# A change to a kernel

A Trainium2 kernel in Tile. Each change is traced through the code before it is run; then its result is given, and at the end why.

## The inputs

From the reference program:

~~~python
D_MODEL = 4096
BATCH = 1
SEQ = 256
DEPTH = 1
DEC_BATCH = 8
DEC_SEQ = 1
PAST_LEN = 2048
PAGE_SIZE = 128
HEAD_DIM = 128
A_HEADS = (3 * D_MODEL) // (8 * HEAD_DIM)
A_KV_HEADS = A_HEADS // 3
A_GROUP = A_HEADS // A_KV_HEADS
A_WIDTH = A_HEADS * HEAD_DIM
A_KV_WIDTH = A_KV_HEADS * HEAD_DIM
WINDOW = 128
ATTN_BLOCK = 128
M_WIDTH = (3 * D_MODEL) // 8
M_HEADS = 6
M_DV = M_WIDTH // M_HEADS
M_DK = M_DV // 2
M_QK_WIDTH = M_HEADS * M_DK
M_CHUNK = 64
C_WIDTH = D_MODEL // 4
C_GROUPS = 8
C_GROUP_WIDTH = C_WIDTH // C_GROUPS
C_CHUNK = 128
D_MIX = A_WIDTH + M_WIDTH + C_WIDTH
IN_SPLITS = (A_WIDTH, A_KV_WIDTH, A_KV_WIDTH, A_WIDTH,
             M_QK_WIDTH, M_QK_WIDTH, M_WIDTH, M_HEADS, M_HEADS, M_WIDTH, M_WIDTH,
             C_WIDTH, C_WIDTH, C_WIDTH)
D_IN = 2 * A_WIDTH + 2 * A_KV_WIDTH + 2 * M_QK_WIDTH + 3 * M_WIDTH + 2 * M_HEADS + 3 * C_WIDTH
EPS = 1e-6
kernel_name = 'hymba_swa_mlstm_chunkmlp_step'
F32 = jnp.float32
~~~

The reference program's inputs, by name, type and shape:

~~~text
x_prompt: float32 [1, 256, 4096]
x_sample: float32 [8, 1, 4096]
cache_win_k: float32 [1, 8, 128, 4, 128]
cache_win_v: float32 [1, 8, 128, 4, 128]
state_mlstm_C: float32 [1, 8, 6, 128, 256]
state_mlstm_n: float32 [1, 8, 6, 128]
state_mlstm_m: float32 [1, 8, 6]
norm_gain: float32 [1, 4096]
w_in: float32 [1, 4096, 13324]
b_if: float32 [1, 2, 6]
attn_sinks: float32 [1, 12]
m_head_gain: float32 [1, 1536]
c_ln_gain: float32 [1, 1024]
c_ln_bias: float32 [1, 1024]
c_w_s: float32 [1, 8, 128, 128]
c_b_s: float32 [1, 8, 128]
w_out: float32 [1, 4096, 4096]
final_gain: float32 [4096]
~~~

## The kernel

This version passes the check below. Parts that the changes do not touch are left out, as marked.

~~~python
import math
from collections import deque
import numpy as np
import concourse.bass as bass
import concourse.tile as tile
from concourse import mybir
from concourse.bass_isa import ReduceOp
F32 = mybir.dt.float32
F32R = mybir.dt.float32r
AF = mybir.ActivationFunctionType
ALU = mybir.AluOpType
AX = mybir.AxisListType
PSUM = bass.MemoryType.PSUM
DRAM = bass.MemoryType.DRAM
P = 128
D = 4096
KT = D // P
TP = 256
TS = 8
T = TP + TS
AH, AKV = 12, 4
MH, DK, DV = 6, 128, 256
CG = 8
EPS = 1e-6
ISQ = 128.0 ** -0.5
NEG = -1.0e30
SLOPES = [2.0 ** (-8.0 * (h + 1) / AH) for h in range(AH)]
O_AQ, O_AK, O_AV, O_AZ = 0, 1536, 2048, 2560
O_MQ, O_MK, O_MV, O_MI, O_MF, O_MO, O_MZ = 4096, 4864, 5632, 7168, 7174, 7180, 8716
O_CU, O_CV, O_CZ = 10252, 11276, 12300
S_M, S_A, S_C = 0, 12, 24
def _groups():
    gr = []
    def quads(tag, o, n):
        for i in range(n):
            gr.append([(tag, 4 * i + j, o + P * (4 * i + j)) for j in range(4)])
# ... lines 37 to 48 left out
    quads("cv", O_CV, 2)
    return gr
GROUPS = _groups()
TABLES = {AF.Exp: "exp", AF.Sqrt: "sqrt", AF.Sigmoid: "sig", AF.Gelu: "gelu", AF.Ln: "ln"}
NG = len(GROUPS)
NGO = 8
KK = 2
NMX = 3
NWARM = 9
LAG = 6.0
NCH = KT // KK
ROW = 320
XOFF = 0
PAD0, PAD1 = 32, 24
SM = {}
def _small_cols():
    off = 0
    for name, n in (("ng", 32), ("fg", 32), ("mhg", 12), ("cg", 8), ("cb", 8), ("slope", 1),
                    ("sinkc", 1), ("sinkr", 12), ("bi", 1), ("bf", 1), ("m0", 8),
                    ("sel", 38), ("id", 128), ("base", 384), ("bases", 128)):
        SM[name] = (off, n)
        off += n
    return off
NSM = _small_cols()
def body(tc, xt, wi, wg, wo, sm, kc, vc, c0, wst, w00, bs, cgain, cbias,
# ... lines 74 to 76 left out
    with ExitStack() as ctx:
        cp = ctx.enter_context(tc.tile_pool(name="const", bufs=1))
        wp = ctx.enter_context(tc.tile_pool(name="wp", bufs=3))
        hp = ctx.enter_context(tc.tile_pool(name="hp", bufs=1))
        dp = ctx.enter_context(tc.tile_pool(name="dp", bufs=1, space=DRAM))
        pm = ctx.enter_context(tc.tile_pool(name="pm", bufs=8 - 1 - NMX, space=PSUM))
        px = ctx.enter_context(tc.tile_pool(name="px", bufs=NMX, space=PSUM))
        pn = ctx.enter_context(tc.tile_pool(name="pn", bufs=1, space=PSUM))
        ctx.enter_context(tc.manual_schedule())
        class Phase:
            def __init__(self, name):
                self.name, self.n, self.cm = name, 0, None
            def switch(self):
                self.close()
                self.cm = tc.tile_pool(name=f"{self.name}{self.n}", bufs=1)
                self.pool = self.cm.__enter__()
                self.n += 1
            def close(self):
                if self.cm is not None:
                    self.cm.__exit__(None, None, None)
                    self.cm = None
            def tile(self, *a, **k):
                return self.pool.tile(*a, **k)
        ph = Phase("ph")
        ph.switch()
        keep = Phase("keep")
        cp.tile([P, PAD0], F32, name="pad0")
        xh = cp.tile([P, KT, ROW], F32R, name="xh")[:, :, XOFF:XOFF + T]
        xl = cp.tile([P, KT, ROW], F32R, name="xl")[:, :, XOFF:XOFF + T]
        yb = cp.tile([P, KT, T], F32, name="yb")
        sms = cp.tile([P, NSM], F32, name="sms")
        ones = cp.tile([P, P], F32, name="ones")
        epsc = cp.tile([P, 2], F32, name="epsc")
        epsc2 = cp.tile([P, 1], F32, name="epsc2")
        rstd = cp.tile([P, T], F32, name="rstd")
        cp.tile([P, PAD1], F32, name="pad1")
        acc = cp.tile([P, KK, T], F32, name="acc")
        def sc(name, i=0, n=None, rows=slice(None)):
            o, w = SM[name]
            return sms[rows, o + i:o + i + (1 if n is None else n)]
        ident = sms[:, SM["id"][0]:SM["id"][0] + P]
        base = sms[:, SM["base"][0]:SM["base"][0] + 384]
        bases = sms[:, SM["bases"][0]:SM["bases"][0] + P]
        def tr(out, in_):
            n = in_.shape[0]
            PE.transpose(out, in_, ident[:n, :n])
        def tt(eng, out, a, b, op):
            eng.tensor_tensor(out, a, b, op)
        clk = {"V": 0.0, "A": 0.0, "G": 0.0, "P": 0.0}
        cur = [None]
        table = [None]
        def size(ap):
            n = 1
            for d in ap.shape[1:]:
                n *= d
            return n
        class Eng:
            def __init__(self, eng, key, fixed, per):
                self.e, self.k, self.f, self.p = eng, key, fixed, per
            def __getattr__(self, name):
                fn = getattr(self.e, name)
                def call(*a, **k):
                    out = a[0] if a else k["out"]
                    if name == "dma_start":
                        cost = 0.1
                    elif name == "reciprocal":
                        cost = self.f + 0.0083 * size(out)
                    elif name in ("matmul", "transpose"):
                        n = size(out)
                        if name == "transpose":
                            cost = 0.11
                        elif out.shape[0] <= 32:
                            cost = 0.128
                        elif a[1].dtype == F32R:
                            cost = 0.113
                        else:
                            cost = max(0.43 if n < 96 else 0.0, 0.0017 * n)
                    else:
                        cost = self.f + self.p * max(size(out), size(a[1]) if len(a) > 1 and hasattr(a[1], "shape") else 0)
                    if k.get("accum_out") is not None:
                        cost += 0.1
                    if name == "activation":
                        ts = TABLES.get(a[2])
                        if ts and ts != table[0]:
                            table[0] = ts
                            cost += 1.28
                    r = cur[0]
                    t = max(clk[self.k], clk["P"], r[1] if r and self.k != "P" else 0.0) + cost
                    if self.k == "P":
                        t = clk["P"] + cost
                    clk[self.k] = t
                    if r:
                        r[1] = max(r[1], t + 0.13)
                    return fn(*a, **k)
                return call
        V = Eng(nc.vector, "V", 0.1, 0.00104)
        A = Eng(nc.scalar, "A", 0.25, 0.00083)
        G = Eng(nc.gpsimd, "G", 0.15, 0.00228)
        PE = Eng(nc.tensor, "P", 0.0, 0.0)
        DQ = nc.sync
        steps = [(g, c) for g in range(NG + NGO) for c in range(NCH)]
        wf_t, wh_t, wl_t = {}, {}, {}
        def load_w(n):
            if n >= len(steps):
                return
            g, c = steps[n]
            src = wi[g] if g < NG else wo[g - NG]
            t = wp.tile([P, KK, 512], F32, name="wf", bufs=3)
            DQ.dma_start(t, src[:, KK * c:KK * c + KK, :])
            wf_t[n] = t
        def split_w(n):
            if n >= len(steps):
                return
            t = wf_t.pop(n)
            hi = wp.tile([P, KK, 512], F32R, name="wh")
            lo = wp.tile([P, KK, 512], F32R, name="wl")
            cur[0] = [None, clk["P"]]
            for sl in ((slice(0, 1), slice(1, 2)) if n == 0 else (slice(0, KK),)):
                A.activation(hi[:, sl], t[:, sl], AF.Copy)
                tt(V, lo[:, sl], t[:, sl], hi[:, sl].bitcast(F32), ALU.subtract)
            cur[0] = None
            wh_t[n], wl_t[n] = hi, lo
        def load_x(s):
            if s < NCH:
                nc.sync.dma_start(yb[:, KK * s:KK * s + KK, :], xt[:, KK * s:KK * s + KK, :])
        def split_x(s):
            if s >= NCH:
                return
            for k in range(KK * s, KK * s + KK):
                if s == 0:
                    V.tensor_scalar(xh[:, k], yb[:, k], sc("ng", k), None, ALU.mult)
                else:
                    A.activation(xh[:, k], yb[:, k], AF.Copy, scale=sc("ng", k))
                V.scalar_tensor_tensor(xl[:, k], yb[:, k], sc("ng", k), xh[:, k].bitcast(F32),
                                       ALU.mult, ALU.subtract)
        SQ = [6, 7, 8, 9] + [s for s in range(NCH) if s not in (6, 7, 8, 9)]
        def square_x(n):
            if n >= NCH:
                return
            sl = yb[:, KK * SQ[n]:KK * SQ[n] + KK, :]
            if n == 0:
                A.activation(acc, sl, AF.Square)
            else:
                q = ph.tile([P, KK, T], F32, name="sq2", tag="vT")
                A.activation(q, sl, AF.Square)
                tt(V, acc, acc, q, ALU.add)
        def rsqrt(out, x, scale, v, t):
            n = out.shape[0]
            V.tensor_scalar(v, x, -0.5 * scale, -0.5 * EPS, ALU.mult, ALU.add)
            A.activation(t, x, AF.Sqrt, scale=scale, bias=epsc[:n, 0:1])
            newton(out, v, t)
        def newton(out, v, t):
            V.reciprocal(out, t)
            tt(V, v, v, out, ALU.mult)
            tt(V, v, v, out, ALU.mult)
            V.scalar_tensor_tensor(out, v, 1.5, out, ALU.add, ALU.mult)
        def norm_factor(ps, parts):
            for i, a in enumerate(parts):
                PE.matmul(ps[:, :T], ones, a, start=(i == 0), stop=(i == len(parts) - 1))
            v = hp.tile([P, T], F32, name="es", bufs=2)
            t = hp.tile([P, T], F32, name="es", bufs=2)
            A.activation(t, ps[:, :T], AF.Sqrt, scale=1.0 / D, bias=epsc[:, 0:1])
            A.activation(v, ps[:, :T], AF.Identity, scale=-0.5 / D, bias=epsc[:, 1:2])
            newton(rstd, v, t)
        def split_y(i):
            A.activation(xh[:, i], yb[:, i], AF.Copy)
            tt(V, xl[:, i], yb[:, i], xh[:, i].bitcast(F32), ALU.subtract)
        gens = deque()
        MAXG = 2
        free = {"mx": NMX, "et": 4, "es": 2, "bias": 2, "pt": 1}
        def wait(tag, n=1):
            while free[tag] < n:
                yield
            free[tag] -= n
        def give(tag):
            free[tag] += 1
        def acq(n=1):
            yield from wait("mx", n)
            ts = [px.tile([P, 512], F32, name="mx") for _ in range(n)]
            return ts if n > 1 else ts[0]
        def rel(n=1):
            free["mx"] += n
        urgent = deque()
        NOW = object()
        def resume(q, r):
            r[1] = clk["P"]
            cur[0] = r
            try:
                d = next(r[0])
                r[1] = clk["P"] if d is NOW else r[1] + 0.3 + (d or 0.0)
            except StopIteration:
                q.remove(r)
            cur[0] = None
        def tick(force=False):
            for r in list(urgent):
                if force or r[1] <= clk["P"]:
                    resume(urgent, r)
            for r in list(gens)[:MAXG]:
                if force or (r[1] <= clk["P"] and max(clk["V"], clk["A"]) < clk["P"] + LAG):
                    resume(gens, r)
        def spawn(g, q=None):
            (gens if q is None else q).append([g, max(clk["P"], clk["V"], clk["A"]) + 0.3])
        def chain(*gs):
            for g in gs:
                yield from g
        st = {}
        def gate_loads():
            wgf = ph.tile([P, KT, 12], F32, name="wgf", tag="big", bufs=2)
            wgs = ph.tile([P, KT, 32], F32, name="wgs", tag="big", bufs=2)
            G.memset(wgs, 0.0)
            DQ.dma_start(wgf, wg)
            st["wgf"], st["wgs"] = wgf, wgs
        def gate_prep():
            tt(V, st["wgs"][:, :, :12], st["wgf"],
               sms[:, :KT].unsqueeze(2).broadcast_to([P, KT, 12]), ALU.mult)
        def gate_mm(m):
            if m == 0:
                st["gps"] = pn.tile([P, 512], F32, name="gps", tag="sn")
            for j in range(4):
                PE.matmul(st["gps"][32 * j:32 * j + 32, :T], st["wgs"][:, 4 * m + j], yb[:, 4 * m + j],
                          start=(m == 0), stop=(m == KT // 4 - 1), tile_position=(0, 32 * j))
        def gate_sum():
            yield from wait("es")
            g4 = hp.tile([P, T], F32, name="es", bufs=2)
            A.activation(g4, st["gps"][:, :T], AF.Copy)
            yield
            ps = yield from acq()
            PE.matmul(ps[:38, :T], sc("sel", 0, 38), g4, start=True, stop=True)
            give("es")
            st["gps"] = ps
            yield from gates()
        def gates():
            ps = st["gps"]
            R = ph.tile([MH, 14, T], F32, name="R", tag="big", bufs=2)
            gi, gf, t0, t1, t2, t3, zz, aa, gg, cm, mt, en = [R[:, i] for i in range(12)]
            G.memset(zz, 0.0)
            for t, b, o in ((gi, "bi", 0), (gf, "bf", 32)):
                tt(V, t, ps[o:o + 6, :T], rstd[:6], ALU.mult)
                V.tensor_scalar(t, t, sc(b, rows=slice(0, 6)), None, ALU.add)
            rel()
            yield
            A.activation(t0, gf, AF.Abs)
# ... lines 319 to 341 left out
            row = hp.tile([MH, TP + 2 * TS], F32, name="grow")
# ... lines 343 to 348 left out
            gd = dp.tile([MH, TP + 2 * TS], F32, name="gd")
            ed = dp.tile([MH, TS], F32, name="ed")
            DQ.dma_start(gd, row)
            DQ.dma_start(ed, en[:, TP:])
            DQ.dma_start(o_mp, mt[:, TP - 1:TP])
            DQ.dma_start(o_ms, mt[:, TP:])
            encol = cp.tile([P, 1], F32, name="encol")
            G.memset(encol, 1.0)
            yield 3.0
            for c in range(4):
                DQ.dma_start(encol[32 * c:32 * c + 12, :],
                            ed.rearrange("h (j c) -> c (h j)", c=4)[c].unsqueeze(1))
            tp = yield from acq()
            for i, src in enumerate((gg, en)):
                for b in range(2):
                    tr(tp[:, (2 * i + b) * 6:(2 * i + b) * 6 + 6], src[:, P * b:P * b + P])
            yield
            gcol = cp.tile([P, 24], F32, name="gcol")
            V.tensor_copy(gcol, tp[:, :24])
            rel()
            st.update(gd=gd, encol=encol, gcol=gcol)
        def head_loads(h):
            cb = ph.tile([P, TS, DV + 1], F32, name="cb", bufs=2)
            while h >= 2 and ("done", h - 2) not in st:
                tick(True)
            def loads():
                for i in (0, 4):
                    DQ.dma_start(cb[:, i:i + 4], c0[h][:, i:i + 4])
                    yield 3.0
            spawn(loads(), urgent)
            st["cb", h] = cb
            if h == 0:
                qp = ph.tile([P, MH, 2, 4, 32], F32, name="qp")
                G.memset(qp, 0.0)
                st["qp"] = qp
        def head(h):
            q, k, vt = st.pop(("mq", h)), st.pop(("mk", h)), st.pop(("mv", h))
            while "gcol" not in st:
                yield
            cb, gcol, qp = st.pop(("cb", h)), st["gcol"], st["qp"]
            bc = ph.tile([P, TP + 2 * TS], F32, name="bc", bufs=2)
            DQ.dma_start(bc, st["gd"][h:h + 1, :].broadcast_to([P, TP + 2 * TS]))
            sp, vp = yield from acq(2)
            PE.matmul(sp[:, 0:256], k[:, 0:P], q[:, 0:TP], start=True, stop=True)
            PE.matmul(sp[:, 256:384], k[:, P:TP], q[:, P:TP], start=True, stop=True)
            for b in range(2):
                for f in range(2):
                    tr(vp[:, 256 * b + P * f:256 * b + P * f + P], vt[:, f, P * b:P * b + P])
            for j in range(2):
                V.tensor_copy(qp[:, h, j, :, 2 * h + j], q[:, TP + 4 * j:TP + 4 * j + 4])
            yield
            tmp = ph.tile([P, 2, P], F32, name="tmp")
            for b in range(2):
                G.affine_select(out=tmp[:, b], in_=bc[:, P * b:P * b + P], pattern=[[1, P]],
                                compare_op=ALU.is_ge, fill=NEG, base=0, channel_multiplier=-1)
            va, kws = st["va"][:, h], st["kws"][:, h]
            A.activation(va[:, :, :DV], vp.rearrange("p (b d) -> p b d", b=2), AF.Copy)
            rel()
            E = ph.tile([P, 384], F32, name="E")
            yield
            A.activation(E[:, 0:P], tmp[:, 0], AF.Exp, bias=gcol[:, h:h + 1])
            A.activation(E[:, P:256], bc[:, P:TP], AF.Exp, bias=gcol[:, h:h + 1])
            A.activation(E[:, 256:384], tmp[:, 1], AF.Exp, bias=gcol[:, 6 + h:7 + h])
            kp = yield from acq()
            for b in range(2):
                tr(kp[:, P * b:P * b + P], k[:, P * b:P * b + P])
            for f in range(2):
                tr(kp[:TS, 256 + P * f:256 + P * f + P], vt[:, f, TP:])
            wsk = hp.tile([P, TS], F32, name="wsk", bufs=2)
            tt(V, wsk, k[:, TP:], bc[:, TP + TS:], ALU.mult)
            yield
            for b in range(2):
                V.tensor_scalar(kws[:, b], kp[:, P * b:P * b + P], E[:, 255 + P * b:256 + P * b],
                                None, ALU.mult)
            tt(V, E, E, sp[:, :384], ALU.mult)
            vs = ph.tile([TS, DV], F32, name="vs")
            A.activation(vs, kp[:TS, 256:512], AF.Copy)
            rel(2)
            yield
            spawn(head_s(h, cb, bc, wsk, vs), gens)
            n0, n1 = yield from acq(2)
            PE.matmul(n0[:, :DV + 1], E[:, 0:P], va[:, 0], start=True, stop=True)
            PE.matmul(n1[:, :DV + 1], E[:, P:256], va[:, 0], start=True, stop=False)
            PE.matmul(n1[:, :DV + 1], E[:, 256:384], va[:, 1], start=False, stop=True)
            yield
            r = hp.tile([P, 12], F32, name="r")
            junk = ph.tile([P, DV], F32, name="junk", tag="tmp")
# ... lines 436 to 444 left out
            tt(V, r[:, 2:4], r[:, 2:4], r[:, 6:8], ALU.mult)
            hn = ph.tile([P, 2, DV], F32, name="hn", tag="vt")
            for b, n in enumerate((n0, n1)):
                V.tensor_scalar(hn[:, b], n[:, :DV], r[:, 2 + b:3 + b], None, ALU.mult)
            rel(2)
            yield
            yp = yield from acq()
            for f in range(2):
                for b in range(2):
                    tr(yp[:, 256 * f + P * b:256 * f + P * b + P], hn[:, b, P * f:P * f + P])
            yield
            ys = yb[:, S_M + 2 * h:S_M + 2 * h + 2, :TP]
            tt(V, ys, ys, yp.rearrange("p (f t) -> p f t", f=2), ALU.mult)
            rel()
        def head_s(h, cb, bc, wsk, vs):
            qp = st["qp"]
            vb = ph.tile([P, TS, DV + 1], F32, name="vb")
            G.memset(vb[:, :, DV:], 1.0)
            vsd = dp.tile([1, TS, DV], F32, name="vsd", bufs=2)
            DQ.dma_start(vsd[0], vs)
            tt(G, cb, cb, bc[:, TP:TP + TS].unsqueeze(2).broadcast_to([P, TS, DV + 1]),
               ALU.mult)
            yield 3.0
            for i in (0, 4):
                DQ.dma_start(vb[:, i:i + 4, :DV], vsd[:, i:i + 4].broadcast_to([P, 4, DV]))
                yield 3.0
            for b in range(TS):
                V.scalar_tensor_tensor(cb[:, b], vb[:, b], wsk[:, b:b + 1], cb[:, b], ALU.mult, ALU.add)
                if b % 4 == 3:
                    yield
            for i in (0, 4):
                DQ.dma_start(o_cs[h][:, i:i + 4], cb[:, i:i + 4])
                yield
            if h == 0:
                st["sn"] = pn.tile([P, 512], F32, name="sn", tag="sn")
            sn = st["sn"]
            for j in range(2):
                for c in range(4):
                    PE.matmul(sn[32 * c:32 * c + 32, :DV + 1], qp[:, h, j, c], cb[:, 4 * j + c],
                              start=(h == 0 and j == 0), stop=(h == MH - 1 and j == 1),
                              tile_position=(0, 32 * c))
            st["done", h] = True
            if h == MH - 1:
                yield from head_sample_end()
        def head_sample_end():
            sn, encol = st["sn"], st["encol"]
            r = hp.tile([P, 12], F32, name="r")
            junk = ph.tile([P, DV], F32, name="junk", tag="tmp")
# ... lines 493 to 500 left out
            hn = ph.tile([P, 2, DV], F32, name="hn", tag="vt")
            V.tensor_scalar(hn[:, 0], sn[:, :DV], r[:, 5:6], None, ALU.mult)
            yield
            yp = yield from acq()
            for f in range(2):
                tr(yp[:, P * f:P * f + P], hn[:, 0, P * f:P * f + P])
            yield
            for f in range(2):
                src = yp[:, P * f:P * f + P].rearrange("p (c q) -> p c q", q=32)[:, :, :12].rearrange(
                    "p c (h j) -> p h j c", j=2)
                for j in range(2):
                    dst = yb[:, S_M:S_M + 12].rearrange("p (h f) t -> p h f t", f=2)[
                        :, :, f, TP + 4 * j:TP + 4 * j + 4]
                    tt(V, dst, dst, src[:, :, j], ALU.mult)
            rel()
        def attn_kv(g):
            kT, vT, vtok = st["kT"], st["vT"], st["vtok"]
            ps = yield from acq()
            for b in range(2):
                tr(ps[:, P * b:P * b + P], vT[:, g, P * b:P * b + P])
            yield
            A.activation(vtok[:, g], ps[:, :256].rearrange("p (b d) -> p b d", b=2), AF.Copy)
            rel()
            DQ.dma_start(o_kv[0, :, g], kT[:, g, P:])
            DQ.dma_start(o_kv[1, :, g], vT[:, g, P:])
        def attn_head(h):
            q = st[("aq", h)]
            g = h // 3
            kT, vtok = st["kT"], st["vtok"]
            yield from wait("bias")
            bias = ph.tile([P, 384], F32, name="bias", bufs=2)
            A.activation(bias, base, AF.Copy, scale=SLOPES[h])
            sp = yield from acq()
            PE.matmul(sp[:, 0:P], q[:, 0:P], kT[:, g, 0:P], start=True, stop=True)
            PE.matmul(sp[:, P:384], q[:, P:TP], kT[:, g, 0:TP], start=True, stop=True)
            yield
            r = hp.tile([P, 8], F32, name="ar", bufs=2)
            for b, (lo, hi) in enumerate(((0, P), (P, 384))):
                V.tensor_tensor_reduce(out=bias[:, lo:hi], in0=bias[:, lo:hi], in1=sp[:, lo:hi], scale=1.0,
                                       scalar=sc("sinkr", h), op0=ALU.add, op1=ALU.max,
                                       accum_out=r[:, b:b + 1])
            rel()
            V.tensor_scalar(r[:, 0:2], r[:, 0:2], -1.0, None, ALU.mult)
            V.tensor_scalar(r[:, 2:4], r[:, 0:2], sc("sinkr", h), None, ALU.add)
            for b, (lo, hi) in enumerate(((0, P), (P, 384))):
                A.activation(bias[:, lo:hi], bias[:, lo:hi], AF.Exp, bias=r[:, b:b + 1],
                             accum_out=r[:, 4 + b:5 + b])
            A.activation(r[:, 2:4], r[:, 2:4], AF.Exp)
            yield
            tt(V, r[:, 6:8], r[:, 4:6], r[:, 2:4], ALU.add)
            V.reciprocal(r[:, 6:8], r[:, 6:8])
            for b, (lo, hi) in enumerate(((0, P), (P, 384))):
                V.tensor_scalar(bias[:, lo:hi], bias[:, lo:hi], r[:, 6 + b:7 + b], None, ALU.mult)
            yield
            tp = yield from acq()
            for b in range(3):
                tr(tp[:, P * b:P * b + P], bias[:, P * b:P * b + P])
            give("bias")
            yield from wait("pt")
            pt = ph.tile([P, 384], F32, name="pt")
            A.activation(pt, tp[:, :384], AF.Copy)
            rel()
            yield
            op = yield from acq()
            PE.matmul(op[:, 0:TP], vtok[:, g, 0], pt[:, 0:256], start=True, stop=False)
            PE.matmul(op[:, P:TP], vtok[:, g, 1], pt[:, 256:384], start=False, stop=True)
            give("pt")
            yield
            ys = yb[:, S_A + h, :TP]
            tt(V, ys, ys, op[:, :TP], ALU.mult)
            rel()
        def attn_sample_loads():
            Kc = ph.tile([P, TS, AKV, P], F32, name="Kc", tag="big", bufs=2)
            Vc = ph.tile([P, TS, AKV, P], F32, name="Vc", tag="big", bufs=2)
            def loads():
                for dst, src in ((Kc, kc), (Vc, vc)):
                    for i in range(0, TS, 2):
                        DQ.dma_start(dst[:, i:i + 2], src[:, i:i + 2])
                        yield 4.0
            spawn(loads(), urgent)
            pad = ph.tile([P, TS, AKV, 32], F32, name="pad")
            prod = ph.tile([P, AKV, 32], F32, name="prod")
# ... lines 583 to 585 left out
        def attn_sample():
            kT, vT, qs, Kc, Vc, pad, prod = [st[n] for n in ("kT", "vT", "qs", "Kc", "Vc", "pad", "prod")]
            for b in range(TS):
                V.tensor_copy(pad[:, b, :, 3 * b:3 * b + 3],
                              qs[:, :, b].rearrange("p (g j) -> p g j", j=3))
            for g in range(AKV):
                tt(V, prod[:, g, :24].rearrange("p (b j) -> p b j", j=3),
                   qs[:, 3 * g:3 * g + 3, :].rearrange("p j b -> p b j"),
                   kT[:, g, TP:].unsqueeze(2).broadcast_to([P, TS, 3]), ALU.mult)
            yield
            sp, sq = yield from acq(2)
            for b in range(TS):
                for g in range(AKV):
                    PE.matmul(sp[32 * g:32 * g + 32, :P], pad[:, b, g], Kc[:, b, g],
                              start=(b == 0), stop=(b == TS - 1), tile_position=(0, 32 * g))
            PE.matmul(sq[:, 0:1], prod.rearrange("p g q -> p (g q)"), ones[:, 0:1], start=True, stop=True)
            yield
            L = ph.tile([P, P + 1], F32, name="Ls")
            r = hp.tile([P, 12], F32, name="r")
            V.scalar_tensor_tensor(L[:, :P], bases, sc("slope"), sp[:, :P], ALU.mult, ALU.add)
            V.tensor_copy(L[:, P:], sq[:, 0:1])
            rel(2)
            V.tensor_reduce(r[:, 0:1], L, axis=AX.X, op=ALU.max)
            V.tensor_scalar(r[:, 0:1], r[:, 0:1], sc("sinkc"), -1.0, ALU.max, ALU.mult)
            A.activation(L, L, AF.Exp, bias=r[:, 0:1], accum_out=r[:, 1:2])
            A.activation(r[:, 2:3], sc("sinkc"), AF.Exp, bias=r[:, 0:1])
            G.memset(pad, 0.0)
            yield
# ... lines 614 to 616 left out
            dg = ph.tile([P, P], F32, name="dg", tag="prod")
            V.tensor_scalar(dg, ident, L[:, P:P + 1], None, ALU.mult)
            yield
            tp = yield from acq()
            tr(tp[:, :P], L[:, :P])
            PE.matmul(tp[:, P:2 * P], ones, dg, start=True, stop=True)
            yield
            pnb = ph.tile([P, P], F32, name="pnb", tag="Ls")
            for b in range(TS):
                V.tensor_copy(pad[:, b, :, 3 * b:3 * b + 3],
                              tp[:, :P].rearrange("p (g q) -> p g q", g=AKV)[:, :, 3 * b:3 * b + 3])
            for g in range(AKV):
                tt(V, pnb[:, 24 * g:24 * g + 24].rearrange("p (b j) -> p b j", j=3),
                   tp[:, P + 32 * g:P + 32 * g + 24].rearrange("p (b j) -> p b j", j=3),
                   vT[:, g, TP:].unsqueeze(2).broadcast_to([P, TS, 3]), ALU.mult)
            rel()
            yield
            op = yield from acq()
            for b in range(TS):
                for g in range(AKV):
# ... lines 637 to 639 left out
            V.tensor_copy(dg, op[:, :P])
            rel()
            yield
            ot = yield from acq()
            tr(ot[:, :P], dg)
            yield
            for g in range(AKV):
                tt(V, pnb[:, 24 * g:24 * g + 24], pnb[:, 24 * g:24 * g + 24],
                   ot[:, 32 * g:32 * g + 24], ALU.add)
                ys = yb[:, S_A + 3 * g:S_A + 3 * g + 3, TP:]
                tt(V, ys, ys, pnb[:, 24 * g:24 * g + 24].rearrange("p (b j) -> p j b", j=3), ALU.mult)
            rel()
        def gmlp_prep():
            wm = ph.tile([P, CG, P], F32, name="wm")
            Z = ph.tile([P, CG, P], F32, name="Z")
            w0 = ph.tile([TS, CG], F32, name="w0")
            wI = ph.tile([TS, CG, TS], F32, name="wI")
            DQ.dma_start(wm, wst)
            DQ.dma_start(Z, bs.rearrange("(o g) t -> o g t", o=1).broadcast_to([P, CG, P]))
            DQ.dma_start(w0, w00.broadcast_to([TS, CG]))
            yield 6.0
            G.affine_select(out=wm, in_=wm, pattern=[[0, CG], [1, P]], compare_op=ALU.is_ge,
                            fill=0.0, base=0, channel_multiplier=-1)
            tt(V, wI, ident[:TS, :TS].unsqueeze(1).broadcast_to([TS, CG, TS]),
               w0.unsqueeze(2).broadcast_to([TS, CG, TS]), ALU.mult)
            yield
            rw = ph.tile([P, CG, P], F32, name="rw")
            nc.gpsimd.partition_all_reduce(rw, wm, P, ReduceOp.add)
            yield 12.0
            for g in range(CG):
                V.scalar_tensor_tensor(Z[:, g], rw[:, g], sc("cb", g), Z[:, g], ALU.mult, ALU.add)
                if g % 2:
                    yield
            gb = ph.tile([P, 2, 1024], F32, name="gb")
            for i, src in enumerate((cgain, cbias)):
                yield 6.0
                DQ.dma_start(gb[:, i], src.broadcast_to([P, 1024]))
            st.update(wm=wm, Z=Z, wI=wI, gb=gb)
        def gmlp_tr(i):
# ... lines 679 to 682 left out
            if i == 0:
                st["TM"] = ph.tile([P, 3, 1024], F32, name="TM")
                st["bst"] = ph.tile([P, 3, 2, 6], F32, name="bst")
            TM, bst = st["TM"], st["bst"]
            for b, n in ((0, P), (1, P), (2, TS)):
                ps = yield from acq()
                for j in range(4):
                    tr(ps[:n, P * j:P * j + P], gl[j][:, P * b:P * b + n])
                A.activation(TM[:n, b, 512 * i:512 * i + 512], ps[:n], AF.Copy)
                rel()
                V.bn_stats(bst[:n, b, i], TM[:n, b, 512 * i:512 * i + 512])
                yield NOW
        def gmlp_ln():
            TM, bst, wm, Z, wI = [st[n] for n in ("TM", "bst", "wm", "Z", "wI")]
            mv = ph.tile([P, 5, 3], F32, name="mvs")
# ... lines 698 to 705 left out
            for g in range(CG):
                ps = yield from acq()
                sl = slice(P * g, P * g + P)
                PE.matmul(ps[:, 0:P], TM[:, 0, sl], wm[:, g], start=True, stop=True)
                PE.matmul(ps[:, P:TP], TM[:, 1, sl], wm[:, g], start=True, stop=True)
                PE.matmul(ps[:, TP:T], TM[:TS, 2, sl], wI[:, g], start=True, stop=True)
                s = ph.tile([P, T], F32, name="sg_s")
                V.scalar_tensor_tensor(s[:, :TP].rearrange("p (b t) -> p b t", b=2),
                                       ps[:, :TP].rearrange("p (b t) -> p b t", b=2), sc("cg", g),
                                       Z[:, g].unsqueeze(1).broadcast_to([P, 2, P]), ALU.mult, ALU.add)
                V.scalar_tensor_tensor(s[:, TP:], ps[:, TP:T], sc("cg", g),
                                       Z[:, g, 0:1].broadcast_to([P, TS]), ALU.mult, ALU.add)
                tt(V, yb[:, S_C + g], yb[:, S_C + g], s, ALU.mult)
                rel()
                split_y(S_C + g)
                st["c", g] = True
                yield NOW
                if g > 0:
                    DQ.dma_start(yb[:, S_C + g - 1, :], xt[:, S_C + g - 1, :])
            DQ.dma_start(yb[:, S_C + g, :], xt[:, S_C + g, :])
            gb = st["gb"]
            for b, n, dst in ((1, P, o_cvp), (2, TS, o_cvs)):
                for c in range(4):
                    for i, op in enumerate((ALU.mult, ALU.add)):
# ... lines 730 to 732 left out
                yield 3.0
                DQ.dma_start(dst, TM[:n, b])
        def gated(kind, i, t):
            yield 1.5 if kind != "cv" else None
            s = t
            if kind not in ("mo", "cv"):
                yield from wait("es")
                s = hp.tile([P, T], F32, name="es", bufs=2)
            if kind == "mo":
# ... lines 742 to 760 left out
            else:
                gl = ph.tile([P, T], F32, name=f"gl{i % 4}", bufs=1)
# ... lines 763 to 765 left out
        def first_norm():
            yield
            ps = yield from acq()
            yield from wait("es", 2)
            norm_factor(ps, [acc[:, 0], acc[:, 1]])
            rel()
# ... lines 772 to 774 left out
            for i in range(8):
                y = yb[:, S_A + i]
                yield from wait("es")
                s = hp.tile([P, T], F32, name="es", bufs=2)
                tt(V, y, y, rstd, ALU.mult)
# ... lines 780 to 784 left out
        def evac(g, kind, i, ps):
            if g <= 1:
                A.activation(yb[:, S_A + i], ps, AF.Copy)
            elif kind in ("mo", "mz", "az", "cz", "cu", "cv"):
# ... lines 789 to 791 left out
                t = hp.tile([P, T], F32, name="et", bufs=4)
                tt(V, t, ps, rstd, ALU.mult)
                spawn(gated(kind, i, t), urgent)
            elif kind == "mq":
                q = ph.tile([P, T], F32, name="q")
                tt(V, q, ps, rstd, ALU.mult)
                st["mq", i] = q
            elif kind == "mk":
                k = ph.tile([P, T], F32, name="k")
                V.scalar_tensor_tensor(k, ps, ISQ, rstd, ALU.mult, ALU.mult)
                st["mk", i] = k
            elif kind == "mv":
                h, f = i
                if f == 0:
                    st["mv", h] = ph.tile([P, 2, T], F32, name="vt")
                tt(V, st["mv", h][:, f], ps, rstd, ALU.mult)
            elif kind in ("ak", "av"):
                if "kT" not in st:
                    st["kT"] = ph.tile([P, AKV, T], F32, name="kT")
                    st["vT"] = ph.tile([P, AKV, T], F32, name="vT")
                    st["vtok"] = ph.tile([P, AKV, 2, P], F32, name="vtok")
                    st["qs"] = ph.tile([P, AH, TS], F32, name="qs")
                tt(V, st["kT" if kind == "ak" else "vT"][:, i], ps, rstd, ALU.mult)
            elif kind == "aq":
                q = ph.tile([P, T], F32, name=f"aq{i % 4}")
# ... lines 817 to 836 left out
        def before_group(g):
            if g < NG:
                x = GROUPS[g][0]
                if x[:2] in (("mq", 0), ("cv", 0)):
                    drain()
                    ph.close()
                    if x[0] == "mq":
                        keep.switch()
                        st["kws"] = keep.tile([P, MH, 2, P], F32, name="kws")
                        st["va"] = keep.tile([P, MH, 2, DV + 1], F32, name="va")
# ... lines 847 to 854 left out
        def final_gain(k):
            A.activation(yb[:, k], yb[:, k], AF.Copy, scale=sc("fg", k))
        def evac_out(i, ps):
            y = yb[:, i]
            tt(V, y, ps, y, ALU.add)
            if i >= KT - 2:
                s = hp.tile([P, T], F32, name="et", bufs=4) if i < KT - 1 else acc[:, 1]
# ... lines 862 to 865 left out
            else:
                s = hp.tile([P, T], F32, name="es", bufs=2)
# ... lines 868 to 876 left out
        def drain():
            while gens or urgent:
                tick(True)
# ... lines 880 to 884 left out
        t = wp.tile([P, KK, 512], F32, name="wf", bufs=3)
# ... lines 886 to 893 left out
        warm = px.tile([P, 512], F32, name="mx")
# ... lines 895 to 903 left out
        for n, (g, c) in enumerate(steps):
            if c == 0:
                before_group(g)
                main_ps = [pm.tile([P, 512], F32, name="mp") for _ in range(4)]
# ... lines 908 to 959 left out
        co = ph.tile([P, MH, DV + 1], F32, name="co")
        yo = ph.tile([P, 2, D], F32, name="yo")
        yos = ph.tile([P, KT, TS], F32, name="yos")
        turned, cps = {}, {}
        def state(h):
            ps = px.tile([P, 512], F32, name="mx")
            cps[h] = ps
            for b in range(2):
                PE.matmul(ps[:, :DV + 1], st["kws"][:, h, b], st["va"][:, h, b], start=(b == 0), stop=(b == 1))
        def state_out(h):
            A.activation(co[:, h], cps[h][:, :DV + 1], AF.Copy)
            if h in (1, 3, 5):
                nc.scalar.dma_start(o_cp[:, h - 1:h + 1], co[:, h - 1:h + 1])
        def turn(q, b):
            ps = pm.tile([P, 512], F32, name="mp")
            for k in range(4):
                tr(ps[:, P * k:P * k + P], yb[:, 4 * q + k, P * b:P * b + P])
            turned[q, b] = ps
        def put(q, b):
            ps, o = turned.pop((q, b)), yo[:, b, 512 * q:512 * q + 512]
            if b == 0:
                A.activation(o, ps, AF.Copy, scale=r[:, 0, 0:1])
            else:
                V.tensor_scalar(o, ps, r[:, 0, 1:2], None, ALU.mult)
        def store(q, b, n):
            sl = slice(512 * q, 512 * (q + n))
            DQ.dma_start(o_y[b, :, sl], yo[:, b, sl])
        turn(0, 0)
        ns = pn.tile([P, 512], F32, name="ns", tag="sn")
# ... lines 989 to 993 left out
        r = hp.tile([P, 3, 2], F32, name="rn")
# ... lines 995 to 997 left out
        nss = px.tile([P, 512], F32, name="mx")
# ... lines 999 to 1001 left out
        for q in range(NGO):
# ... lines 1003 to 1012 left out
            if q == 4:
                rs = hp.tile([P, 3, TS], F32, name="rs")
# ... lines 1015 to 1027 left out
_OUTS = {
# ... lines 1029 to 1031 left out
def _layout(inp):
    a = {k: np.asarray(v) for k, v in inp.items()}
    C = np.ascontiguousarray
# ... lines 1035 to 1055 left out
    def put(name, v, r=P):
        o, n = SM[name]
        sm[:r, o:o + n] = v
# ... lines 1059 to 1089 left out
_INS = ["xt", "wi", "wg", "wo", "sm", "kc", "vc", "c0", "wst", "w00", "bs", "cgain", "cbias"]
def kernel(**inputs):
# ... lines 1092 to 1096 left out
    for name in _INS:
        args[name] = nc.dram_tensor(name, arrays[name].shape, F32, kind="ExternalInput").ap()
    for name, shape in _OUTS.items():
        args[name] = nc.dram_tensor(name, shape, F32, kind="ExternalOutput").ap()
# ... lines 1101 to 1103 left out
    y, ys = r["o_y"].reshape(TP, D), r["o_ys"].transpose(2, 1, 0).reshape(TS, D)
# ... lines 1105 to 1115 left out
~~~

## The check

Each version is built for the chip and then run in the instruction-level simulator with its race detector on. The run must end, and the outputs must be finite and agree with the reference within bounds. A version can fail by a data race, a semaphore race, a deadlock, NaN or inf, wrong values, a read of memory that it has not written, or a refusal by the build. The simulator fills memory that was never written with NaN and refuses most reads of bytes that still belong to an earlier tile. Tile gives a tile its slot at its first write; tiles of one tag take their slots in the order in which the code first writes them, while other ready work may be reordered; a deadlock over slots is found when the kernel is built.

## Change 1, to the kernel above

~~~diff
--- before.py
+++ after.py
@@ -120,6 +120,14 @@
         def tr(out, in_):
             n = in_.shape[0]
             PE.transpose(out, in_, ident[:n, :n])
+        def flip_out(name, blocks, n, **k):
+            d = dp.tile([P, n, P], F32, name=name, **k)
+            DQ.dma_start(d, blocks)
+            return d
+        def flip_in(dst, d):
+            v = d.rearrange("(i c) n (j r) -> j c n i r", i=4, j=4)
+            for j in range(4):
+                DQ.dma_start(dst[32 * j:32 * j + 32].rearrange("p n (i r) -> p n i r", i=4), v[j])
         def tt(eng, out, a, b, op):
             eng.tensor_tensor(out, a, b, op)
         clk = {"V": 0.0, "A": 0.0, "G": 0.0, "P": 0.0}
@@ -141,7 +149,7 @@
                         cost = 0.1
                     elif name == "reciprocal":
                         cost = self.f + 0.0083 * size(out)
-                    elif name in ("matmul", "transpose"):
+                    elif self.k == "P" and name in ("matmul", "transpose"):
                         n = size(out)
                         if name == "transpose":
                             cost = 0.11
@@ -242,7 +250,7 @@
             A.activation(xh[:, i], yb[:, i], AF.Copy)
             tt(V, xl[:, i], yb[:, i], xh[:, i].bitcast(F32), ALU.subtract)
         gens = deque()
-        MAXG = 2
+        MAXG = 3
         free = {"mx": NMX, "et": 4, "es": 2, "bias": 2, "pt": 1}
         def wait(tag, n=1):
             while free[tag] < n:
@@ -388,12 +396,17 @@
             cb, gcol, qp = st.pop(("cb", h)), st["gcol"], st["qp"]
             bc = ph.tile([P, TP + 2 * TS], F32, name="bc", bufs=2)
             DQ.dma_start(bc, st["gd"][h:h + 1, :].broadcast_to([P, TP + 2 * TS]))
-            sp, vp = yield from acq(2)
+            sp = yield from acq()
             PE.matmul(sp[:, 0:256], k[:, 0:P], q[:, 0:TP], start=True, stop=True)
             PE.matmul(sp[:, 256:384], k[:, P:TP], q[:, P:TP], start=True, stop=True)
+            va, kws = st["va"][:, h], st["kws"][:, h]
+            V.transpose(kws.rearrange("p b t -> p (b t)"), k[:, :TP])
             for b in range(2):
                 for f in range(2):
-                    tr(vp[:, 256 * b + P * f:256 * b + P * f + P], vt[:, f, P * b:P * b + P])
+                    V.transpose(va[:, b, P * f:P * f + P], vt[:, f, P * b:P * b + P])
+            bt = ph.tile([P, 4, P], F32, name="bt")
+            for f in range(2):
+                V.transpose(bt[:, 0, 32 * f:32 * f + 32], vt[:, f, T - 32:])
             for j in range(2):
                 V.tensor_copy(qp[:, h, j, :, 2 * h + j], q[:, TP + 4 * j:TP + 4 * j + 4])
             yield
@@ -401,31 +414,30 @@
             for b in range(2):
                 G.affine_select(out=tmp[:, b], in_=bc[:, P * b:P * b + P], pattern=[[1, P]],
                                 compare_op=ALU.is_ge, fill=NEG, base=0, channel_multiplier=-1)
-            va, kws = st["va"][:, h], st["kws"][:, h]
-            A.activation(va[:, :, :DV], vp.rearrange("p (b d) -> p b d", b=2), AF.Copy)
-            rel()
             E = ph.tile([P, 384], F32, name="E")
             yield
+            kd = flip_out("kd", kws, 2, bufs=2)
+            vd = [flip_out("vd", va[:, b, :DV].rearrange("p (f t) -> p f t", f=2), 2, bufs=4) for b in range(2)]
+            vsd = dp.tile([TS, 2, 4, 32], F32, name="vsd", bufs=2)
+            for i in range(4):
+                DQ.dma_start(vsd[:, :, i], bt[32 * i + 24:32 * i + 32, 0, 0:64].rearrange("p (f r) -> p f r", f=2))
             A.activation(E[:, 0:P], tmp[:, 0], AF.Exp, bias=gcol[:, h:h + 1])
             A.activation(E[:, P:256], bc[:, P:TP], AF.Exp, bias=gcol[:, h:h + 1])
             A.activation(E[:, 256:384], tmp[:, 1], AF.Exp, bias=gcol[:, 6 + h:7 + h])
-            kp = yield from acq()
+            yield 4.0
+            flip_in(kws, kd)
             for b in range(2):
-                tr(kp[:, P * b:P * b + P], k[:, P * b:P * b + P])
-            for f in range(2):
-                tr(kp[:TS, 256 + P * f:256 + P * f + P], vt[:, f, TP:])
+                flip_in(va[:, b, :DV].rearrange("p (f t) -> p f t", f=2), vd[b])
             wsk = hp.tile([P, TS], F32, name="wsk", bufs=2)
             tt(V, wsk, k[:, TP:], bc[:, TP + TS:], ALU.mult)
-            yield
+            wk = hp.tile([P, 2], F32, name="wk", bufs=2)
+            V.tensor_copy(wk, E[:, 255:384:128])
+            tt(V, E, E, sp[:, :384], ALU.mult)
+            rel()
+            spawn(head_s(h, cb, bc, wsk, vsd), gens)
+            yield 8.0
             for b in range(2):
-                V.tensor_scalar(kws[:, b], kp[:, P * b:P * b + P], E[:, 255 + P * b:256 + P * b],
-                                None, ALU.mult)
-            tt(V, E, E, sp[:, :384], ALU.mult)
-            vs = ph.tile([TS, DV], F32, name="vs")
-            A.activation(vs, kp[:TS, 256:512], AF.Copy)
-            rel(2)
-            yield
-            spawn(head_s(h, cb, bc, wsk, vs), gens)
+                V.tensor_scalar(kws[:, b], kws[:, b], wk[:, b:b + 1], None, ALU.mult)
             n0, n1 = yield from acq(2)
             PE.matmul(n0[:, :DV + 1], E[:, 0:P], va[:, 0], start=True, stop=True)
             PE.matmul(n1[:, :DV + 1], E[:, P:256], va[:, 0], start=True, stop=False)
@@ -448,25 +460,28 @@
                 V.tensor_scalar(hn[:, b], n[:, :DV], r[:, 2 + b:3 + b], None, ALU.mult)
             rel(2)
             yield
-            yp = yield from acq()
+            bt = ph.tile([P, 4, P], F32, name="bt")
             for f in range(2):
                 for b in range(2):
-                    tr(yp[:, 256 * f + P * b:256 * f + P * b + P], hn[:, b, P * f:P * f + P])
-            yield
+                    V.transpose(bt[:, 2 * f + b], hn[:, b, P * f:P * f + P])
+            yield 0.5
+            btd = flip_out("hnd", bt, 4, bufs=2)
+            yield 4.0
+            yt = hn.rearrange("p b (f t) -> p (b f) t", f=2)
+            flip_in(yt, btd)
+            yield 6.0
             ys = yb[:, S_M + 2 * h:S_M + 2 * h + 2, :TP]
-            tt(V, ys, ys, yp.rearrange("p (f t) -> p f t", f=2), ALU.mult)
-            rel()
-        def head_s(h, cb, bc, wsk, vs):
+            tt(V, ys, ys, yt.rearrange("p (f b) t -> p f (b t)", f=2), ALU.mult)
+        def head_s(h, cb, bc, wsk, vsd):
             qp = st["qp"]
             vb = ph.tile([P, TS, DV + 1], F32, name="vb")
             G.memset(vb[:, :, DV:], 1.0)
-            vsd = dp.tile([1, TS, DV], F32, name="vsd", bufs=2)
-            DQ.dma_start(vsd[0], vs)
             tt(G, cb, cb, bc[:, TP:TP + TS].unsqueeze(2).broadcast_to([P, TS, DV + 1]),
                ALU.mult)
             yield 3.0
             for i in (0, 4):
-                DQ.dma_start(vb[:, i:i + 4, :DV], vsd[:, i:i + 4].broadcast_to([P, 4, DV]))
+                DQ.dma_start(vb[:, i:i + 4, :DV], vsd.rearrange("(o t) f i r -> o t (f i r)", o=1)[:, i:i + 4]
+                            .broadcast_to([P, 4, DV]))
                 yield 3.0
             for b in range(TS):
                 V.scalar_tensor_tensor(cb[:, b], vb[:, b], wsk[:, b:b + 1], cb[:, b], ALU.mult, ALU.add)
@@ -515,12 +530,14 @@
             rel()
         def attn_kv(g):
             kT, vT, vtok = st["kT"], st["vT"], st["vtok"]
-            ps = yield from acq()
-            for b in range(2):
-                tr(ps[:, P * b:P * b + P], vT[:, g, P * b:P * b + P])
-            yield
-            A.activation(vtok[:, g], ps[:, :256].rearrange("p (b d) -> p b d", b=2), AF.Copy)
-            rel()
+            yield from wait("pt")
+            bt = ph.tile([P, 384], F32, name="bt")
+            V.transpose(bt[:, :TP], vT[:, g, :TP])
+            yield 0.5
+            btd = flip_out("vtd", bt[:, :TP].rearrange("p (n t) -> p n t", n=2), 2, bufs=2)
+            yield 3.0
+            give("pt")
+            flip_in(vtok[:, g], btd)
             DQ.dma_start(o_kv[0, :, g], kT[:, g, P:])
             DQ.dma_start(o_kv[1, :, g], vT[:, g, P:])
         def attn_head(h):
@@ -551,20 +568,20 @@
             V.reciprocal(r[:, 6:8], r[:, 6:8])
             for b, (lo, hi) in enumerate(((0, P), (P, 384))):
                 V.tensor_scalar(bias[:, lo:hi], bias[:, lo:hi], r[:, 6 + b:7 + b], None, ALU.mult)
-            yield
-            tp = yield from acq()
-            for b in range(3):
-                tr(tp[:, P * b:P * b + P], bias[:, P * b:P * b + P])
-            give("bias")
             yield from wait("pt")
-            pt = ph.tile([P, 384], F32, name="pt")
-            A.activation(pt, tp[:, :384], AF.Copy)
-            rel()
-            yield
+            bt = ph.tile([P, 384], F32, name="bt")
+            V.transpose(bt, bias)
+            yield 0.5
+            btd = flip_out("ptd", bt.rearrange("p (n t) -> p n t", n=3), 3, bufs=2)
+            yield 3.0
+            give("pt")
+            pt = bias
+            flip_in(pt.rearrange("p (n t) -> p n t", n=3), btd)
+            yield 4.0
             op = yield from acq()
             PE.matmul(op[:, 0:TP], vtok[:, g, 0], pt[:, 0:256], start=True, stop=False)
             PE.matmul(op[:, P:TP], vtok[:, g, 1], pt[:, 256:384], start=False, stop=True)
-            give("pt")
+            give("bias")
             yield
             ys = yb[:, S_A + h, :TP]
             tt(V, ys, ys, op[:, :TP], ALU.mult)
~~~

### Trace

1. The hunks in order.
 - `flip_out`/`flip_in`: new DRAM tiles `[P, n, P]` from `dp`. One DMA goes out and four come back, all on `DQ = nc.sync`.
 - `Eng` cost test: PE costs are limited to key "P".
 - `MAXG` goes from 2 to 3.
 - `head`, first part: `vp` and `kp` PSUM tiles and the `vs` SBUF tile go. `bt`, `kd`, `vd`, `wk` and a DRAM `vsd` `[TS,2,4,32]` arrive, and `head_s` is spawned before `yield 8.0`.
 - `head`, end: `yp` goes. A second `bt` and `hnd` arrive, and `hn` (tag "vt", one slot) is refilled in place.
 - `head_s`: reads the caller's `vsd`.
 - `attn_kv`: PSUM goes; `bt` and `vtd` arrive under token "pt".
 - `attn_head`: `pt` becomes `bias`; `bt`, `ptd`; `give("bias")` moves later.

2. Does the flip give a full transpose? The Trainium skill states that the Vector transpose covers 32x32 blocks only, so `d[32i+c, 32j+r] = in[32i+r, 32j+c]`. The view `"(i c) n (j r) -> j c n i r"` sends this to `dst[32j+c, n, 32i+r]`. For i=1, j=2, c=3, r=4, `dst[67, 36]` gets `in[36, 67]`. For i=j=0 it is the plain block, and for i=j=3 the last block. The index map is right. The partition stays in dim 0 of each SBUF side (`dst[32*j:32*j+32]`); the blocking of partitions is on the DRAM side.

3. Head operands. `va[:, b, P*f:...]` is the transpose of `vt[:, f, P*b:...]`, and `vd[b]` has n = f, which matches the view given to `flip_in`. Column DV of `va` is untouched; its writer is in unseen lines of `before_group`, as before. For `vsd`, `vt[:, f, T-32:]` covers times 232..263, so rows 24..31 of each block are the eight samples. `bt[32*i+24:32*i+32, 0, 0:64]` gives `vsd[t, f, i, r] = vt[32i+r, f, 256+t]`, and `(f i r)` is DV order 128f+32i+r. `E[:, 255:384:128]` is columns 255 and 383, the same two as before, copied before `tt(V, E, E, sp...)`. Every value is as needed.

4. The tail of `head`. `bt[:, 2*f+b]` holds the pair (f, b); `flip_in(yt, btd)` puts it in flat slot 2f+b of `hn`, and `"p (f b) t -> p f (b t)"` reads it in that order. Only 64 columns of the first `bt` are written, and only those 64 are read. Reads stay inside written bytes.

5. Operand rules. The Vector transposes are SBUF to SBUF, fp32, start at partition 0 on both sides, with extents 32, 128, 256 and 384, all multiples of 32. The `kws` view `p b t -> p (b t)` is contiguous. No DMA or new Vector input touches PSUM, so the removed PSUM copies leave no illegal path.

6. PSUM tokens. `head` holds one "mx" for `sp`, frees it after the E product, then asks for two of three. No bank is held across an `acq(2)` by the same generator, so the bank waits that went with `vp`, `kp` and `yp` leave no unmatched `rel`.

7. Attention slots. In `attn_head` the order is `wait("pt")`, `V.transpose(bt, bias)`, `flip_out`, `give("pt")`. A second `bt` cannot be written in the code before the first one's DMA is issued. `flip_in` follows `give` with no yield. `bias` is given back only after the `op` matmuls. Is `vtok` flipped in before a head reads it? The spawn order is in code left out (`after_group`), so no fault can be shown.

8. Space in the mLSTM phase. `bt` adds 2048 bytes, `vs` leaves with 1024, `wk` adds about 64: near 1.1 KiB net. The printed tiles add up as follows. Const about 123,008; `wp` 9 x 4096 = 36,864; `hp` about 7,700; `keep` 6144 + 12,352 = 18,496. Phase before: `cb` 16,448, `vb` 8224, `qp` 6144, `bc` 2176, `E` 1536, `tmp` 1024, `vs` 1024, `q` and `k` 2112, `vt` 2112, giving 40,800. The sum is about 226,900 before and 228,000 after, against 224 KiB = 229,376. It still fits under the active size. The skill's usable figure, near 208 KiB, is below even the passing sum, so the limit in force cannot be fixed from it. A refusal stays a small risk.

9. Which tiles share tag "vt" with one slot? They are `vt` from `evac`, `hn` in `head`, and `hn` in `head_sample_end`. Previously the readers of `hn` in `head` were PE transposes, soon after its write. Now the last reader is on V: `tt(V, ys, ys, yt.rearrange(...), ALU.mult)`, after `yield 0.5`, `yield 4.0` and `yield 6.0`. Can another "vt" write be issued on V inside that window? It would wait for a slot that only a later V instruction can free.

10. Trace h = 5 by the kernel's own clock, from time e at the spawn of `head_s`.
 - `head` resumes near e+8.3. The matmuls end near e+9.8, and `hn` is written near e+12.5 (middle lines left out). `bt` is written near e+14.5, `flip_out` issued near e+15.4, `flip_in` near e+19.7, and the `ys` product near e+26.
 - `head_s` starts near e+0.2. The Pool product of 2056 elements costs 0.15 + 4.69, then `yield 3.0`: near e+8.6. Two loads with `yield 3.0` reach e+15.2. Eight V updates reach e+19, and the two stores with yields reach e+19.7. The `sn` matmuls follow, then at once `head_sample_end`.
 - Its `V.tensor_scalar(hn[:, 0], sn[:, :DV], ...)` therefore comes at about e+20 to e+23, between head 5's write of `hn` and its `ys` product.

11. The consequence in that order: the second `hn` needs the only "vt" slot. That slot is freed after head 5's `ys` product, which stands behind it on V. If V keeps the traced order, as `tc.manual_schedule()` suggests, V waits on itself. For h = 0 and a middle h there is no `head_sample_end`; the next "vt" writer is `evac` of the next head. Head time is near 12 + 26 by these counts against about 43 per group of 16 steps, if a group is one head, which the left-out `_groups` lines decide. That margin is positive but thinner.

12. Does forced draining remove the overlap? If `drain()` follows head 5 directly, each `tick(True)` resumes both generators once. After the spawn, `head` ends at the sixth resume (more if the omitted middle lines hold yields). `head_s` at its sixth has only issued its first store. Then `hn` is free before `head_sample_end`. Whether groups run between head 5 and `("cv", 0)` is left out, so this stays open.

13. The unguarded `bt` in `head` would need two heads alive at once, and heads are a group apart by the count in step 11.

14. Weighing: arithmetic, indices and tokens hold. The fault met first, if any, is the one-slot tag "vt" held across 10.5 units of yields while `head_sample_end` writes the same tag on the same engine. It depends on the group after head 5 and on V keeping traced order; a build-time slot deadlock is the forecast, with a pass close behind.

Verdict before the run: it deadlocks (chance of passing: 45 in 100).

### Result

The version deadlocked.

~~~text
DeadlockException: Deadlock detected!
Tile vt_8958 (needed by I-8959, InstTensorTensor from kernel.py::178) is waiting for a slot of tag 'vt' (without tag= or offset=, a tile's tag is its name) of pool 'ph1' (bufs=1); all of that tag's slots are held by hn_8830.
Tile mp_9025 (needed by I-9045, InstMatmult from kernel.py::178) is waiting for a slot of tag 'mp' (without tag= or offset=, a tile's tag is its name) of pool 'pm' (bufs=4); all of that tag's slots are held by mp_8378, mp_8379, mp_9023, mp_9024.
Tile wh_9059 (needed by I-9061, InstActivation from kernel.py::178) is waiting for a slot of tag 'wh' (without tag= or offset=, a tile's tag is its name) of pool 'wp' (bufs=3); all of that tag's slots are held by wh_8893, wh_8928, wh_9029.
If the tiles on a line above must be live at the same time, raise bufs= for their tag or give some of them another tag.
  line 1118, in kernel: with tile.TileContext(nc) as tc:
~~~

## Trying a fix

Step 9 names the one-slot tag, but step 11 expects another writer. The message has `vt_8958`, first written by a tensor-tensor instruction: the `mv` product in `evac`. Its slot belongs to `hn_8830`, likely the preceding head's. The change keeps `hn` through `flip_out`, `flip_in` and yields of 0.5, 4.0 and 6.0; its last reader is the `ys` product on V, traced after the `evac` product that needs the slot. The `mp` line (`mp_8378`, `mp_8379` unread) and the `wh` line likely follow from that stop. A repair must take `hn` out of "vt" without another 2048 bytes; this one holds the result in `bt`, and keeps the next user of `bt` and `tmp` away until the `ys` product is issued. The same guard belongs before `head_sample_end`.

~~~diff
--- before.py
+++ after.py
@@ -392,5 +392,5 @@
         def head(h):
             q, k, vt = st.pop(("mq", h)), st.pop(("mk", h)), st.pop(("mv", h))
-            while "gcol" not in st:
+            while "gcol" not in st or (h > 0 and ("end", h - 1) not in st):
                 yield
             cb, gcol, qp = st.pop(("cb", h)), st["gcol"], st["qp"]
@@ -456,21 +456,19 @@
             rsqrt(r[:, 6:8], r[:, 4:6], 1.0 / DV, r[:, 8:10], r[:, 10:12])
             tt(V, r[:, 2:4], r[:, 2:4], r[:, 6:8], ALU.mult)
-            hn = ph.tile([P, 2, DV], F32, name="hn", tag="vt")
+            bt = ph.tile([P, 4, P], F32, name="bt")
             for b, n in enumerate((n0, n1)):
-                V.tensor_scalar(hn[:, b], n[:, :DV], r[:, 2 + b:3 + b], None, ALU.mult)
+                hn = ph.tile([P, DV], F32, name="hn", tag="tmp")
+                V.tensor_scalar(hn, n[:, :DV], r[:, 2 + b:3 + b], None, ALU.mult)
+                for f in range(2):
+                    V.transpose(bt[:, 2 * f + b], hn[:, P * f:P * f + P])
             rel(2)
-            yield
-            bt = ph.tile([P, 4, P], F32, name="bt")
-            for f in range(2):
-                for b in range(2):
-                    V.transpose(bt[:, 2 * f + b], hn[:, b, P * f:P * f + P])
             yield 0.5
             btd = flip_out("hnd", bt, 4, bufs=2)
             yield 4.0
-            yt = hn.rearrange("p b (f t) -> p (b f) t", f=2)
-            flip_in(yt, btd)
+            flip_in(bt, btd)
             yield 6.0
             ys = yb[:, S_M + 2 * h:S_M + 2 * h + 2, :TP]
-            tt(V, ys, ys, yt.rearrange("p (f b) t -> p f (b t)", f=2), ALU.mult)
+            tt(V, ys, ys, bt.rearrange("p (f b) t -> p f (b t)", f=2), ALU.mult)
+            st["end", h] = True
         def head_s(h, cb, bc, wsk, vsd):
             qp = st["qp"]
@@ -501,4 +499,6 @@
             st["done", h] = True
             if h == MH - 1:
+                while ("end", h) not in st:
+                    yield
                 yield from head_sample_end()
         def head_sample_end():
~~~

In `head`, `hn` now lives only across adjacent V instructions in the 1024-byte "tmp" slot, so an `evac` product of tag "vt" no longer waits on a later `ys` product. `bt` keeps its 2048 bytes and no tag grows. The two guards wait on generators already inside the `MAXG` window. What stays is timing: if heads fall a whole group behind, `q`, `k` or `vt` of the next head would meet unread ones, and left-out lines could hide another such overlap. Chance of passing: 70 in 100.

The patched version passed the check.

The run confirms that `hn` in "tmp", with the result in `bt`, cures the fault for the check; the patched version was not run on a chip. "must take `hn` out of "vt" without another 2048 bytes" is too strong: no run fixes the space limit, and delaying the next `vt` was open. Neither guard was tested alone. "The same guard belongs before `head_sample_end`" is also stronger than the printed lines support: with `hn` out of "vt", they show no tile of head 5 live from its `flip_out` to its `ys` product under a tag that `head_sample_end` writes. The first gives up the overlap of one head's tail with the next head's start.

## Why change 1 failed

The deciding rule lies behind the message: a tag with bufs=1 has one slot, and a tile keeps it until its last use, read or write, is done. The kernel enters `tc.manual_schedule()`, so an instruction on V cannot wait for a slot that only a later V instruction frees.

Before the change the readers of `hn` in `head` were PE transposes, issued after one `yield` and an `acq()`, and the product read PSUM `yp` instead. None of these readers was on V.

On a chip. The build stops while the instructions are being ordered, so no program exists and nothing reaches a chip.

The trace in hindsight. The forecast was right. Step 9 decided it: tag "vt", one slot, `hn` now read late on V. The second writer was wrong. Step 11, "the second `hn` needs the only "vt" slot", follows from the tag but is not the wait that the message reports: the blocked tile is `vt_8958`, made in `evac`. A head with another `vt` still to come is meant, so not h = 5. Step 11, "That margin is positive but thinner", is false: the next head's `vt` came before `hn` was free. Step 13 cleared the unguarded `bt` in `head` "by the count in step 11", and that clearance falls with the margin: a head was still unfinished when the next head's `vt` was due, so two heads could be alive at once. Step 14, "while `head_sample_end` writes the same tag" and "depends on the group after head 5", is false likewise. Steps 10 and 11 rested on left-out lines for timing. The doubt about space in step 8 closes for this size: the patched version keeps `bt` and `wk`, and its slots there add up to the same bytes as in the failing one.

To carry over. When a change makes a tile of a one-slot tag live across generator yields, list every other writer of that tag, including the next iteration's `evac`, and check that none is emitted before the tile's last reader on that reader's own queue, or on a queue whose later work that reader waits for.
